# A change to a kernel

A Trainium2 kernel in raw Bass. Each change is traced through the code before it is run; then its result is given, and at the end why.

## The inputs

From the reference program:

~~~python
D_MODEL = 1024
BATCH = 1
SEQ = 256
DEPTH = 2
DEC_BATCH = 8
DEC_SEQ = 4
PAST_LEN = 2048
PAGE_SIZE = 128
N_MIXERS = 4
GROUP_W = D_MODEL // N_MIXERS
MIX_W = N_MIXERS * GROUP_W
HEAD_DIM = 64
N_HEADS = GROUP_W // HEAD_DIM
SSM_STATE = 64
SSM_GROUPS = 2
CONV_W = 4
D_FF = ((8 * D_MODEL // 3 + 127) // 128) * 128
CHUNK = 64
EPS = 1e-6
ROPE_BASE = 10000.0
RET_IN = 4 * GROUP_W
SSM_CONV_CH = GROUP_W + 2 * SSM_GROUPS * SSM_STATE
SSM_IN = GROUP_W + SSM_CONV_CH + N_HEADS
GDN_CONV_CH = 3 * GROUP_W
GDN_IN = GDN_CONV_CH + GROUP_W + 2 * N_HEADS
MLSTM_IN = 4 * GROUP_W + 2 * N_HEADS
IN_DIM = RET_IN + SSM_IN + GDN_IN + MLSTM_IN
kernel_name = "hymba_four_recurrent_group_decoder_step"
~~~

The reference program's inputs, by name, type and shape:

~~~text
x_prompt: float32 [1, 256, 1024]
x_sample: float32 [8, 4, 1024]
state_ret: float32 [2, 8, 4, 64, 64]
state_ssm: float32 [2, 8, 4, 64, 64]
state_ssm_conv: float32 [2, 8, 3, 512]
state_gdn: float32 [2, 8, 4, 64, 64]
state_gdn_conv: float32 [2, 8, 3, 768]
state_mlstm_C: float32 [2, 8, 4, 64, 64]
state_mlstm_n: float32 [2, 8, 4, 64]
state_mlstm_m: float32 [2, 8, 4]
w_in: float32 [2, 1024, 3860]
w_out: float32 [2, 1024, 1024]
norm_sandwich: float32 [2, 6, 1024]
ffn_w_gate: float32 [2, 2, 1024, 2816]
ffn_w_up: float32 [2, 2, 1024, 2816]
ffn_w_down: float32 [2, 2, 2816, 1024]
ret_norm: float32 [2, 256]
ssm_conv_w: float32 [2, 4, 512]
ssm_conv_b: float32 [2, 512]
ssm_dt_bias: float32 [2, 4]
ssm_A_log: float32 [2, 4]
ssm_D: float32 [2, 4]
ssm_norm: float32 [2, 256]
gdn_conv_w: float32 [2, 4, 768]
gdn_dt_bias: float32 [2, 4]
gdn_A_log: float32 [2, 4]
gdn_norm: float32 [2, 256]
mlstm_i_bias: float32 [2, 4]
mlstm_f_bias: float32 [2, 4]
mlstm_norm: float32 [2, 256]
~~~

## The kernel

This version passes the check below. Parts that the changes do not touch are left out, as marked.

~~~python
from contextlib import ExitStack
import numpy as np
import concourse.bass as bass
from concourse import mybir
F32 = mybir.dt.float32
F32R = mybir.dt.float32r
ALU = mybir.AluOpType
ACT = mybir.ActivationFunctionType
AX = mybir.AxisListType.X
P = 128
D = 1024
KT = D // P
# ... lines 13 to 17 left out
T = SEQ + NS
H, HD = 4, 64
# ... lines 20 to 39 left out
NPT = 30
# ... lines 41 to 47 left out
RING = 4
SLOT = KT * 256
DOWN = (8, 8, 6)
PAIRS = FT // 2
FFN_SLOTS = 2 * PAIRS + 4 * len(DOWN)
N_IN = len(BLOCKS)
POS_FFN = (0, FFN_SLOTS + N_IN + 4)
POS_IN = FFN_SLOTS
POS_OUT = POS_IN + N_IN
# ... lines 57 to 107 left out
    pos = np.concatenate([np.arange(SEQ), PAST + np.arange(NS) % LS]).astype(np.float32)
# ... lines 109 to 195 left out
def trunk_kernel(nc, I, O):
    ctx = ExitStack()
    with ctx:
# ... lines 199 to 204 left out
        def sem(name):
            if name not in named:
                named[name] = ctx.enter_context(nc.semaphore(name))
            return named[name]
# ... lines 209 to 212 left out
        big, bigR = sb2("big", [P, NPT, T])
        y, yR = sb2("y", [P, KT, T])
        ring, ringR = sb2("ring", [P, RING, SLOT])
# ... lines 216 to 284 left out
        aH, mH, urow = mrows[0:H, 0, :], mrows[0:H, 2, :], mrows[:, 1, :]
# ... lines 286 to 292 left out
        mm = sb("mm", [H, DEPTH, NB])
# ... lines 294 to 310 left out
        m_splitR = part(whighR[:, 1, :], 1024, 3, T)
# ... lines 312 to 339 left out
        ps = ctx.enter_context(nc.psum_tensor("ps", [P, 8, 512], F32))
# ... lines 341 to 382 left out
        QT = {"gdn": 0, "ssd": 11, "ret": 14, "ml": 22}
        KTL = {"gdn": 2, "ssd": 10, "ret": 16, "ml": 24}
        VTL = {"gdn": 4, "ssd": 8, "ret": 18, "ml": 26}
# ... lines 386 to 389 left out
        LOW = [VTL["ret"], VTL["ret"] + 1, VTL["ssd"], VTL["ssd"] + 1, VTL["gdn"], VTL["gdn"] + 1, QT["gdn"], QT["gdn"] + 1]
        def pair(ap, n0, n1):
            return ap[:, n0:n1, :].rearrange("p k t -> p (k t)")
        RAW = {m: big[:, VTL[m]:VTL[m] + 2, :] for m in MIX}
        SQ = {"gdn": sq[:, :, :], "ret": big[:, 16:18, :], "ssd": big[:, 10:12, :], "ml": big[:, 24:26, :]}
        RN = {"gdn": sg[:, :, :], "ret": big[:, 14:16, :], "ml": big[:, 6:8, :]}
        BANK1 = (2, 0, 3, 6)
        DOWN_BANK = (4, 5, 2, 3, 0, 1, 2, 3)
        DOWN_H = (8, 16, FT)
        def solve_rows(gq, a):
            return rows(gq if a == 0 else 1 - gq)
        def slot_of(m, b, a):
            return 2 * b + a if m == "ssd" else 2 * a + b
        def rows(b):
# ... lines 404 to 410 stand in the diff
        def high(pos):
            if pos == POS_OUT:
                return wout
            if POS_OUT < pos < POS_FFN[1]:
                return whighR[:, (pos - POS_OUT) % 2]
            return whead if pos in HEAD else whighR[:, pos % 2]
        w_in_s = [sem(f"weights_loaded_{s}") for s in range(RING)]
# ... lines 418 to 423 left out
        def used(l, pos):
            for f in range(2):
# ... lines 426 to 428 left out
                if 2 * PAIRS <= n < FFN_SLOTS:
# ... lines 430 to 432 left out
                    return sem("post_product_done"), l * 24 + 16 * f + 2 * mp + 2
            if pos < POS_OUT:
                return sem("proj_done"), l * NPT + 2 * (pos - POS_IN) + 2
            return sem("post_product_done"), l * 24 + 8 + 2 * (pos - POS_OUT) + 2
        def ring_pos(l, pos):
            s, i = pos % RING, pos // RING
            per = PER_SLOT - (1 if s == (POSITIONS - 1) % RING else 0)
# ... lines 440 to 443 left out
        def _(sp):
            def hold(s, v):
                sp.wait_ge(s, v)
                sp.sem_inc(sem("sp_held"), 1)
            def load(l, pos, rows, src, free=None):
                if free is None:
                    if pos >= RING:
                        free = used(l, pos - RING)
                    elif l:
                        free = used(l - 1, POSITIONS - RING + pos if pos < RING - 1 else POSITIONS - RING - 1)
                    else:
                        free = sem("y_done"), Y_CREDIT
                hold(*free)
                s = pos % RING
# ... lines 458 to 479 left out
            def mixer_states(l):
# ... lines 481 to 495 left out
                hold(sem("sadd_read"), when("sadd_read", l, "ret"))
# ... lines 497 to 499 left out
                hold(sem("sadd_read"), when("sadd_read", l, "gdn"))
                store_samples("s_gdn", SX["gdn"], sem("mixers_stored"))
                hold(sem("sadd_read"), when("sadd_read", l, "ssd"))
# ... lines 503 to 529 left out
        def _(pe):
            def mm(out, lhsT, rhs, start=True, stop=True, **k):
                return pe.matmul(out, lhsT, rhs, start=start, stop=stop, **k)
            def tr(out, in_):
                return pe.transpose(out, in_, ident[0:in_.shape[0], 0:in_.shape[0]])
            def hold(s, v):
                pe.wait_ge(s, v)
                pe.sem_inc(sem("pe_held"), 1)
            def slot_ready(l, pos, j=0):
                hold(sem("weights_split"), l * N_POS + pos + 1 + j * 4)
            hdnR = hdn[:, :, :].bitcast(F32R)
# ... lines 541 to 575 left out
            def product(out, pos, t, rows, xh, xl, start=True, stop=True, order=range(KT)):
                wl, wh = ringR[:, pos % RING], high(pos)
                cols = [slice(k * 256 + t * P, k * 256 + t * P + P) for k in range(rows)]
                for k in range(rows):
                    mm(out, wh[:, cols[k]], xh[:, k, :], start and k == 0, False)
                for k in range(rows):
                    mm(out, wl[:, cols[k]], xh[:, k, :], False, False)
                for k in range(rows):
                    g = mm(out, wh[:, cols[k]], xl[:, order[k], :], False, stop and k == rows - 1)
                return g
# ... lines 586 to 597 left out
            def ffn(l, f):
                post = 2 * f
                tile = l * 44 + f * 22
                def pair(pos, tile0, j):
                    for n, done in enumerate(("gate_done", "up_done")):
                        slot_ready(l, pos + n, j)
                        for t in range(2):
                            hold(sem("h_done" if n else "silu_done"), tile0 + t + 1)
                            product(ps[:, 2 * t + n, 0:T], pos + n, t, KT, hdnR, yR)\
# ... lines 607 to 616 left out
                for mp in range(4):
                    for part, nk in enumerate(DOWN):
                        if mp == 0:
                            hold(sem("h_done"), l * 44 + f * 22 + DOWN_H[part] + H_CREDIT)
                        slot_ready(l, pos + 3 * mp + part)
                        ks = slice(8 * part, 8 * part + nk)
                        for t in range(2):
                            m = 2 * mp + t
                            if part == 0:
                                hold(sem("y_done"), l * 24 + post * 8 + m + 1)
                            d = product(ps[:, DOWN_BANK[m], 0:T], pos + 3 * mp + part, t, nk, bigR[:, ks], lowR[:, ks],
                                        part == 0, part == 2)
                            if part == 2:
                                d.then_inc(sem("post_product_done"), 1)
                        if part < 2:
                            d.then_inc(sem("down_part_done"), 1)
            def norm_sums(l, post):
# ... lines 634 to 643 left out
                if more:
                    pe.wait_ge(sem("crossed"), n)
                    mm(ps[:, 5, 0:T], ones, prodB, False, True)
                    pe.wait_ge(sem("y_done"), n + Y_CREDIT)
# ... lines 648 to 655 left out
                ins.then_inc(sem(kind), 1)
# ... lines 657 to 670 stand in the diff
                return g
            def mixers(l):
                l1 = l + 1
                def tile(i):
                    hold(sem("proj_read"), l * NPT + i - 1)
# ... lines 676 to 681 stand in the diff
                    for n, (w, a) in enumerate(gate_parts):
# ... lines 683 to 696 left out
                def cumulated():
                    hold(sem("late_const_loaded"), 16)
                    hold(sem("proj_read"), l * NPT + 4)
# ... lines 700 to 809 left out
                def rotated():
                    hold(sem("x_level"), level_count(l, 1, 1, 6))
                    hold(sem("er_read"), l1)
                    hold(sem("proj_read"), l * NPT + RET_T + 4)
# ... lines 814 to 826 left out
                def turned():
# ... lines 828 to 831 left out
                    for c, (o, L) in enumerate(CH):
# ... lines 833 to 839 stand in the diff
                    hold(sem("m_rows_arg"), 2 * l1)
                    for a in range(2):
                        mm(ps[:, 5, 160 * a:160 * a + 160], pair_sel(PART["ml"], a), m_splitR[PART["ml"], 0, P:T])
# ... lines 843 to 852 left out
                    tiles = (KTL[m],) if m == "ssd" else (KTL[m], KTL[m] + 1)
# ... lines 854 to 870 left out
                def decay(m, c, bank):
                    if c < 2:
                        mm(ps[:, bank, :], identR, bc(negR, 1, 4), True, False)
                        for a in range(2):
                            h = slot_of(m, c, a)
                            out = ps[:, bank, :].rearrange("p (i a n) -> p i a n", i=2, a=2)[:, :, a, :]
                            row = m_splitR[PART[m], 2, 0:SEQ] if m == "ml" else cumR[m][:, 0:SEQ]
                            g = mm(out, head_sel(PART[m], h), row.rearrange("p (i n) -> p i n", i=2), False, a == 1)
                    else:
                        mm(ps[:, bank, 0:NS], identR, neg4R, True, False)
                        for h in range(H):
                            out = ps[toks(h), bank, 0:NS]
                            if m == "ml":
                                g = mm(out, C("nident", H)[:, h:h + 1].broadcast_to([H, NS]), mH[:, SEQ:T], False)
# ... lines 885 to 932 left out
                def old_values(c, banks):
                    if c == 1:
                        need("state_first", l, "gdn")
                        for a in range(2):
                            for b in range(2):
                                g = mm(ps[:, banks[b], a * HD:(a + 1) * HD], kb[rows(b), a, P:SEQ], S1["gdn"][rows(b), a, 0:HD])
                    else:
                        states_in(l1, "gdn")
                        need("qx_ready", l, "gdn")
                        for h in range(H):
                            for bp in range(4):
                                g = mm(ps[toks(h), banks[0], 0:HD], KQX[:, h, bp, :], SX["gdn"][:, bp, h, 0:HD],
                                       bp == 0, bp == 3)
                    mark(g, "old_values", l, c)
# ... lines 947 to 1005 left out
                def weights_sum(c, bank):
                    o, L = CH[c]
                    for t in range(2):
                        halves = [(2 * t, 0), (2 * t + 1, 1)]
                        place = {h: ps[rows(p), bank, t * L:(t + 1) * L] for h, p in halves}
                        for h, p in halves:
                            if c == 1:
                                mm(place[h], S1["ml"][rows(p), t, HD:HE].broadcast_to([HD, HD]), big[rows(p), QT["ml"] + t, P:SEQ],
                                   True, False)
                        for h, p in halves:
                            g = mm(place[h], ones[:, 0:HD], DT["ml"][:, p, c, t, :], c == 0, True)
                    for t in range(2):
                        g = mm(ps[:, bank, 256 + t * L:256 + (t + 1) * L], pair_sel(PART["ml"], t), m_splitR[PART["ml"], 1, o:o + L])
                    g.then_inc(sem("den_done"), 1)
# ... lines 1020 to 1046 left out
                def sums(m, banks):
                    need("out_squared", l, m)
                    if m == "ssd":
                        for n in range(2):
                            g = mm(ps[:, banks[0], 0:T], ones, SQ[m][:, n, :], n == 0, n == 1)
                    else:
                        for n in range(2):
                            g = mm(ps[:, banks[n], 0:T], bdones, SQ[m][:, n, :])
                    mark(g, "out_summed", l, m)
                def states_in(l1, m):
                    hold(sem("states_loaded_" + m), l1 * {"ssd": 64}.get(m, 128))
                def after(kind, *key):
                    need(kind, l, *key)
                first(l, 3 * l + 1, POS_IN, [[ps[:, 2 * n + t, 0:T] for t in range(2)] for n in range(2)],
                      ("proj_done", "proj_done"))
# ... lines 1062 to 1113 left out
                dups("gdn", 6)
                tile(28)
                corner_t()
# ... lines 1117 to 1124 stand in the diff
                new_values(0, 2)
                after("values_copied", "ret")
# ... lines 1127 to 1131 left out
                hold(sem("proj_read"), l1 * NPT)
                scores2("ret", 1)
                after("new_copied", 0)
# ... lines 1135 to 1142 stand in the diff
                after("probs_ready", "ret", 2)
# ... lines 1144 to 1148 left out
                dups("ret", 0)
# ... lines 1150 to 1153 left out
                old_values(2, (3,))
# ... lines 1155 to 1186 left out
                after("sadd_read", "ret")
                sums("ret", (0, 1))
# ... lines 1189 to 1192 left out
                dups("ssd", 7)
                after("out_root", "ret")
# ... lines 1195 to 1203 left out
                after("sadd_read", "gdn")
# ... lines 1205 to 1207 left out
                sums("gdn", (2, 3))
# ... lines 1209 to 1217 left out
                after("probs_ready", "ml", 1)
# ... lines 1219 to 1231 stand in the diff
                out("ml", 1, 4)
                state("ml", 1, 5)
                samples_back("ml", 1)
# ... lines 1235 to 1251 stand in the diff
                g = tr(ps[0:2, 7, 3 * P:4 * P], S1["ml"][:, :, HD:].rearrange("p a o -> p (a o)"))
                g.then_inc(sem("last_turned"), 1)
            for l in range(DEPTH):
                if l == 0:
                    norm_first()
# ... lines 1257 to 1269 stand in the diff
                norm_sums(l, 2)
            pe.wait_ge(sem("y_done"), 24 * DEPTH + Y_CREDIT)
# ... lines 1272 to 1277 left out
        def _(act):
# ... lines 1279 to 1284 left out
            act.sem_inc(sem("y_done"), Y_CREDIT)
# ... lines 1286 to 1294 left out
            def upper(l, pos, rows=KT, free=None, j=0):
# ... lines 1296 to 1299 left out
                A(high(pos)[:, 0:rows * 256], ring[:, s, 0:rows * 256], ACT.Copy)\
                    .then_inc(sem("weights_high"), 1)
            def next_upper(l, pos):
                if POS_OUT + 2 < pos < POS_FFN[1] + 2 and pos not in HEAD:
                    free = used(l, POS_OUT + 1 if pos < POS_FFN[1] else POS_OUT + 2)
                elif pos == POS_OUT + 2:
                    free = None
# ... lines 1307 to 1314 stand in the diff
                act.preload_act_table_set("natural_log_exp_and_others")
            def root(l, src, out, done):
# ... lines 1317 to 1331 stand in the diff
                root(l, ps[:, 4, 0:T], rrow[:, :], "rrow_ready")
# ... lines 1333 to 1337 left out
                upper_hdn(tr + 1)
            def products(l, post, ms):
                for m in ms:
                    g = gpost[:, l, post, m:m + 1]
                    n = l * 24 + post * 8 + m
                    act.wait_ge(sem("post_product_done"), n + 1)
                    if m >= 2:
                        act.wait_ge(sem("sums_added"), added(l, post, m) - 1)
                    src = ps[:, BANK1[m % 4] if post == 1 else DOWN_BANK[m], 0:T]
                    A(sq[:, m % 2, :], src, ACT.Square).then_inc(sem("squared"), 1)
                    A(y[:, m, :], src, ACT.Copy, scale=g).then_inc(sem("gained"), 1)
                    A(sg[:, m % 2, :], src, ACT.Square, scale=g).then_inc(sem("y_done"), 1)
            def ffn(l, f):
# ... lines 1351 to 1366 left out
                logs()
# ... lines 1368 to 1375 left out
                if f == 0:
                    next_upper(l, POS_IN)
# ... lines 1378 to 1385 left out
            def need(kind, l, *key):
                act.wait_ge(sem(kind), when(kind, l, *key))
            def mixers(l):
                l1 = l + 1
                def evacuate(i):
                    act.wait_ge(sem("proj_done"), l * NPT + i + 1)
                    src = ps[:, i if i < 4 else i % 2, 0:T]
                    if i in CONV_T:
                        ct = CONV_T.index(i)
                        A(big[:, i, 0:SEQ], src[:, 0:SEQ], ACT.Identity, bias=cbias[:, ct:ct + 1], scale=taps[:, ct, 3:4])
                        A(xP[:, ct, 3:], src[:, 0:SEQ], ACT.Copy)
                        g = A(xS[:, ct, :, 3:], src[:, SEQ:].rearrange("p (b t) -> p b t", t=LS), ACT.Copy)
                    elif i in (6, 7, 20, 21):
                        g = A(big[:, i, :], src, ACT.Silu)
                    elif i >= 28:
                        g = A(big[:, i, :], src, ACT.Tanh, scale=0.5)
                    elif i in (16, 17, 24, 25):
                        g = A(big[:, i, :], src, ACT.Copy, scale=HD ** -0.5)
                    else:
                        g = A(big[:, i, :], src, ACT.Copy)
                    g.then_inc(sem("proj_read"), 1)
                    if i % 2 and 1 < i < NPT - 3:
                        next_upper(l, POS_IN + (i + 3) // 2)
# ... lines 1409 to 1430 left out
                def qk_roots():
# ... lines 1432 to 1436 left out
                    A(sq[:, :, :], sq[:, :, :], ACT.Exp, scale=-0.5).then_inc(sem("qk_norms_read"), 1)
# ... lines 1438 to 1468 left out
                def x_copies():
                    act.wait_ge(sem("x_turned_first"), l * 2 + 1)
                    A(XX[:, :, :, 0, :, :].rearrange("p a c b n -> p a c (b n)"),
                      ps[:, 2:4, 0:GW].rearrange("p a (c n) -> p a c n", c=2), ACT.Copy).then_inc(sem("x_copied"), 1)
                    act.wait_ge(sem("x_turned_first"), l * 2 + 2)
                    A(XX2[:, 0, :], ps[:, 7, NS:2 * NS], ACT.Copy).then_inc(sem("x_copied"), 1)
# ... lines 1475 to 1484 left out
                def corner_ends():
                    act.wait_ge(sem("level_y"), level_count(l, 6))
                    for a in range(2):
                        g = A(at_full[0:HD, :, :, a, HD:P].rearrange("p b c n -> p c b n"),
                              ps[0:HD, 2 + a, GW:2 * GW].rearrange("p (c b n) -> p c b n", c=2, b=2), ACT.Copy, scale=-1.0)
                    g.then_inc(sem("corner_done"), 1)
# ... lines 1491 to 1522 left out
                def roots(m, banks):
                    need("out_summed", l, m)
                    if m == "ssd":
                        link(l, A(lnr[:, :], ps[:, banks[0], 0:T], ACT.Ln, bias=epsc[:, :], scale=1.0 / GW))
                        g = A(lnr[:, :], lnr[:, :], ACT.Exp, scale=-0.5)
                    else:
                        for n in range(2):
                            g = A(RN[m][:, n, :], ps[:, banks[n], 0:T], ACT.Ln, bias=epsc[:, :], scale=1.0 / HD)
                        link(l, g)
                        g = A(RN[m], RN[m], ACT.Exp, scale=-0.5)
                    mark(g, "out_root", l, m)
                def mixed_high(m):
# ... lines 1535 to 1538 left out
                    g = A(hdn[:, ot:ot + 2, :].bitcast(F32R), RAW[m], ACT.Copy)
                    mark(g, "mixed_high", l, m)
                def snat_copy(i, bank):
                    act.wait_ge(sem("snat_turned"), l * 2 + i + 1)
                    A(SX["ssd"][:, 2 * i:2 * i + 2, :, :].rearrange("p b h d -> p (b h d)"), ps[:, bank, :], ACT.Copy)\
                        .then_inc(sem("snat_read"), 1)
                def floors(c, bank):
# ... lines 1546 to 1548 left out
                    A(RN["ml"][:, :, o:o + L], ps[:, bank, 256:256 + 2 * L].rearrange("p (t n) -> p t n", t=2), ACT.Exp, scale=-1.0)\
# ... lines 1550 to 1553 left out
                def samples_decayed(pairs):
                    for bp in range(4)[pairs]:
                        for h in range(H):
                            v = SX["ml"][:, bp, h, :]
                            g = A(v, v, ACT.Copy, scale=decS[:, 48 + bp * H + h:49 + bp * H + h])
# ... lines 1559 to 1561 left out
                next_upper(l, POS_IN + 2)
# ... lines 1563 to 1570 left out
                logs()
# ... lines 1572 to 1577 left out
                decay_exps("gdn", 0, 4)
                decay_exps("gdn", 1, 5)
                evacuate(16)
                decay_exps("gdn", 2, 6)
# ... lines 1582 to 1594 left out
                evacuate(22)
                sample_silu(1)
# ... lines 1597 to 1610 stand in the diff
                first_state("ret", 4)
                act.wait_ge(sem("m_tok_done"), l1)
                A(er[:, 4:6, :], B(5, 2, 160), ACT.Exp).then_inc(sem("m_tok_read"), 1)
                decay_exps("ssd", 0, 6)
                decay_exps("ssd", 1, 7)
# ... lines 1616 to 1618 left out
                decay_exps("ssd", 2, 1)
# ... lines 1620 to 1622 left out
                A(cols[:, 8:9], cols[:, 8:9], ACT.Exp, scale=-1.0)
# ... lines 1624 to 1637 left out
                decay_exps("ml", 0, 4)
                decay_exps("ml", 1, 5)
                tokens_copy("ssd", 6)
                mixed_high("ret")
                decay_exps("ml", 2, 1)
# ... lines 1643 to 1647 left out
                upper(l, POS_OUT)
# ... lines 1649 to 1652 left out
                samples_decayed(slice(0, 2))
                floors(1, 6)
                act.wait_ge(sem("stored_ssd"), l1 * 64)
                upper(l, POS_OUT + 1)
                samples_decayed(slice(2, 4)).then_inc(sem("ml_decayed"), 1)
# ... lines 1658 to 1661 left out
            for l in range(DEPTH):
# ... lines 1663 to 1665 left out
                between(l, 0, POS_IN + 1)
                mixers(l)
                for i in (2, 3):
                    next_upper(l, POS_OUT + i)
# ... lines 1670 to 1679 left out
            for c, (o, L) in enumerate(CH):
                A(xtok_s[0:L, c, 0:512], ps[0:L, (0, 2, 5)[c], :], ACT.Copy).then_inc(sem("x_half_read"), 1)
# ... lines 1682 to 1685 left out
        def _(dve):
# ... lines 1687 to 1722 left out
            def lower(out, in_, high):
                return TT(out, in_, high, ALU.subtract)
            def lower_weights(l, pos, rows=KT, j=0):
                dve.wait_ge(sem("weights_high"), l * N_POS + pos + 1 + j * 4)
                n = rows * 256
                lower(ringR[:, pos % RING, 0:n], ring[:, pos % RING, 0:n], high(pos)[:, 0:n].bitcast(F32)).then_inc(sem("weights_split"), 1)
            def normed(tr, i, k):
                STT(y[:, k, :], x[:, k, :], gn[:, i // 6, i % 6, k:k + 1], r2row[:, :], ALU.mult, ALU.mult)\
                    .then_inc(sem("hdn_full"), 1)
            def low_halves(tr):
                for n in range(2):
                    ks = slice(4 * n, 4 * n + 4)
                    dve.wait_ge(sem("hdn_high"), tr * 8 + 4 * n + 4)
                    lower(yR[:, ks, :], y[:, ks, :], hdn[:, ks, :]).then_inc(sem("hdn_low"), 1)
            def norm_first():
# ... lines 1738 to 1745 stand in the diff
            def add_squares(l, p, m):
# ... lines 1747 to 1761 left out
                dve.wait_ge(sem("y_done"), n + 1 + Y_CREDIT)
# ... lines 1763 to 1769 left out
            def between(l, p, after):
# ... lines 1771 to 1779 left out
                for ks in ((k,) for k in range(KT)) if last else ((0,), (1,), (2, 3), (4, 5), (6, 7)):
                    n = len(ks)
                    ys, xs = (v[:, ks[0]:ks[0] + n, :] for v in (y, x))
                    link(l, TT(ys, ys, bc(rrow[:, :], 1, n), ALU.mult))
                    TT(xs, xs, ys, ALU.add).then_inc(sem("x_done"), n)
                    if not last:
                        if ks[0] == 0:
                            dve.wait_ge(sem("r2_ready"), tr + 2)
                        dve.wait_ge(sem("x_done"), KT * (tr + 1) + ks[-1] + 1)
                        for k in ks:
                            normed(tr + 1, 6 * l + 2 * p + 2, k)
                if not last:
                    low_halves(tr + 1)
                    lower_weights((tr + 1) // 3, after)
# ... lines 1794 to 1811 left out
            def ffn(l, f):
                base = POS_FFN[f]
                def hidden(i, tile, t):
                    dve.wait_ge(sem("silu_done"), i + 1 + H_CREDIT)
                    dve.wait_ge(sem("up_done"), i + 1)
                    h, hR, highR = (v[:, bass.ds(tile, 1), :].rearrange("p o t -> p (o t)")
                                    for v in (low, lowR, bigR))
# ... lines 1819 to 1850 left out
                elif l + 1 < DEPTH:
                    lower_weights(l + 1, 0)
                add_squares(l, 2 * f, KT - 2)
                add_squares(l, 2 * f, KT - 1)
                between(l, 2 * f, POS_IN + 1 if f == 0 else 1)
# ... lines 1856 to 1860 left out
            def need(kind, l, *key):
                dve.wait_ge(sem(kind), when(kind, l, *key))
            def mixers(l):
# ... lines 1864 to 1867 left out
                def weights(n):
                    lower_weights(l, POS_IN + n)
                def conv(ct):
                    i = CONV_T[ct]
                    dve.wait_ge(sem("proj_read"), l * NPT + i + 1)
# ... lines 1873 to 1879 left out
                def sample_conv(n):
                    c0, c1 = ((0, 6), (6, 10))[n]
                    dve.wait_ge(sem("proj_read"), l * NPT + CONV_T[c1 - 1] + 1)
# ... lines 1883 to 1894 left out
                    CP(last[:, c0:c1, 3:27].rearrange("p c (b j) -> p c b j", j=3), xS[:, c0:c1, :, LS:LS + 3])\
                        .then_inc(sem("last_ready"), 1)
# ... lines 1897 to 1927 left out
                def qk_normed():
                    dve.wait_ge(sem("qk_norms_read"), l1)
                    STT(big[:, 0:2, :], big[:, 0:2, :], HD ** -0.5, sg[:, :, :], ALU.mult, ALU.mult)
                    link(l, TT(big[:, 2:4, :], big[:, 2:4, :], sq[:, :, :], ALU.mult))
                    dve.wait_ge(sem("beta_rows_done"), l1)
                    TT(kb[:, :, :], big[:, 2:4, :], ps[:, 6:8, 0:T], ALU.mult).then_inc(sem("kb_ready"), 1)
                def spread_decays():
                    TT(Gx[:, 0:16].rearrange("p (a h) -> p a h", h=H), bc(G[0:NS, 2, 4:8], 1, 4),
# ... lines 1936 to 1938 left out
                def triangle():
                    dve.wait_ge(sem("gram_done"), l * 2 + 1)
                    need("decay_ready", l, "gdn", 1)
                    for b in range(2):
                        g = TT(at_full[:, b, :, :, :], B(2 + b, 2, 2, P), DT["gdn"][:, b, :, :, :], ALU.mult)
                    link(l, g)
                    for a in range(2):
                        for gq in range(2):
                            r = rows(gq)
                            g = TT(XX[solve_rows(gq, a), a, :, 1, :, :], at_full[r, :, :, a, gq * HD:(gq + 1) * HD].rearrange("p b c n -> p c b n"),
                                   bc(bc(level[r, 0, :], 1, 2), 1, 2), ALU.mult)
                    link(l, g)
                    for a in range(2):
                        g = TT(XX[:, a, :, 1, :, :], XX[:, a, :, 1, :, :], bc(bc(C("id64"), 1, 2), 1, 2), ALU.add)
                    g.then_inc(sem("xt_first"), 1)
                    dve.wait_ge(sem("gram_done"), l * 2 + 2)
                    need("decay_ready", l, "gdn", 2)
                    TT(at2[:, :], ps[:, 7, 0:NS], DT2["gdn"], ALU.mult).then_inc(sem("at2_ready"), 1)
                    dve.wait_ge(sem("at2_ready"), l1)
                    link(l, TT(XX2[:, 1, :], at2[:, :], level4[:, 0, :], ALU.mult))
                    TT(XX2[:, 1, :], XX2[:, 1, :], C("id32"), ALU.add).then_inc(sem("xt_first"), 1)
# ... lines 1960 to 1983 left out
                def m_rows():
# ... lines 1985 to 1988 left out
                    link(l, dve.tensor_tensor_scan(mH[:, :], C("reset", H), aH[:, :], 0.0, ALU.add, ALU.max))
                    TT(mR, mR, mH[:, :], ALU.add)
                    CP(mL[:, 0:SEQ].rearrange("p (c n) -> p c n", c=2), bc(mH[:, P - 1:SEQ:P], 2, P))
                    CP(mL[:, SEQ:].rearrange("p (b t) -> p b t", t=LS), bc(mH[:, SEQ + LS - 1::LS], 2, LS))
                    dve.memset(mPv[:, 0:P], 0.0)
                    CP(mPv[:, P:SEQ], mH[:, P - 1:P].broadcast_to([H, P]))
                    link(l, CP(mPv[:, SEQ:].rearrange("p (b t) -> p b t", t=LS), bc(mmc[:, :], 2, LS)))
                    TT(eI[:, :], mPv[:, :], mH[:, :], ALU.subtract)
                    TT(eD[:, :], mPv[:, :], mL[:, :], ALU.subtract).then_inc(sem("m_rows_arg"), 1)
                def m_lows():
                    dve.wait_ge(sem("m_rows_ready"), l1)
                    TT(m_splitR[NS:NS + H, 0:2, :], mrows[0:H, 0:2, :], m_splitR[0:H, 0:2, :].bitcast(F32), ALU.subtract)
                    STT(m_splitR[NS:NS + H, 2, :], mH, -1.0, m_splitR[0:H, 2, :].bitcast(F32), ALU.mult, ALU.subtract).then_inc(sem("m_rows_arg"), 1)
                def m_tokens(bank):
                    dve.wait_ge(sem("m_tok_done"), l1)
                    mtk = lambda n: ps[:, bank, 12 * n:12 * n + 12].rearrange("p (c h) -> p c h", h=H)
                    for r, cc in ((P, slice(0, 2)), (NS, slice(2, 3))):
# ... lines 2006 to 2055 left out
                def probs(m, banks):
                    for b in range(2):
                        need("scores_done", l, m, b)
                        if m != "ret":
                            need("decay_ready", l, m, b)
                        if m == "ret":
                            g = TT(DT[m][:, b, :, :, :], B(banks[b], 2, 2, P), bc(retD[:, b::2, :], 1, 2), ALU.mult)
                        elif m == "ssd":
                            g = TT(DT[m][:, b, :, :, :], bc(B(banks[b], 2, P), 2, 2), DT[m][:, b, :, :, :], ALU.mult)
                        else:
                            g = TT(DT[m][:, b, :, :, :], B(banks[b], 2, 2, P), DT[m][:, b, :, :, :], ALU.mult)
                        mark(g, "probs_ready", l, m, b)
# ... lines 2068 to 2079 left out
                def masked_queries(m, bank):
                    need("dup_done", l, m)
                    if m == "ml":
                        need("out_done", l, "ssd", 2)
                    g = TT(QX[m][:, :, :, :], bc(B(bank, H, NS), 2, 4), bc(bmask, 1, H), ALU.mult)
                    if m == "gdn":
                        g = TT(KQX[:, :, :, :], bc(B(bank, H, NS, off=P), 2, 4), bc(bmask, 1, H), ALU.mult)
                    mark(g, "qx_ready", l, m)
# ... lines 2088 to 2104 left out
                def sample_state(m):
                    w, banks = HW[m], BANKS[m]
                    need("sadd_done", l, m)
                    if m == "ml":
                        dve.wait_ge(sem("ml_decayed"), l1)
                    else:
                        need("samples_decayed", l, m)
                    for a in range(2):
                        if m == "ssd":
                            g = TT(Snat[:, a, :, :], Snat[:, a, :, :], B(banks[a], NB, HD), ALU.add)
                        else:
                            v = SX[m][:, :, 2 * a:2 * a + 2, 0:w]
                            p0, p1 = banks[2 * a:2 * a + 2]
                            new = ps[:, p0:p1 + 1:p1 - p0, 0:4 * w].rearrange("p h (n d) -> p n h d", n=4)
                            g = TT(v, v, new, ALU.add)
                    mark(g, "sadd_read", l, m)
# ... lines 2121 to 2150 left out
                def rooted(m):
                    need("out_root", l, m)
                    if m == "ssd":
                        nb = NORM[m]
                        for n in range(2):
                            g = STT(RAW[m][:, n, :], RAW[m][:, n, :], pcol[:, nb + n:nb + n + 1], lnr[:, :], ALU.mult, ALU.mult)
                    else:
                        g = TT(RAW[m], RAW[m], RN[m], ALU.mult)
                    mark(g, "mixed", l, m)
                def split(m):
                    need("mixed_high", l, m)
                    ot = OUT_T[m]
                    lo = LOW[ot]
                    mark(lower(bigR[:, lo:lo + 2, :], RAW[m], hdn[:, ot:ot + 2, :]), "mixed_ready", l, m)
# ... lines 2165 to 2186 left out
                conv(7)
                cumulated()
                qk_normed()
                weights(8)
                spread_decays()
                triangle()
                weights(9)
                conv(8)
                conv(9)
                mask(1)
                weights(10)
                update(1)
                sample_conv(1)
# ... lines 2200 to 2212 left out
                probs("gdn", (4, 5))
# ... lines 2214 to 2220 left out
                TT(qi[:, :, :], bc(big[:, QT["ssd"], P:T], 1, 2), er[:, 0:2, :], ALU.mult).then_inc(sem("qi_ready"), 1)
                masked_queries("gdn", 6)
                keys_in("ret", 4, 5)
                keys_in2("ret", 7)
                dve.wait_ge(sem("proj_read"), l1 * NPT)
                dve.wait_ge(sem("proj_done"), l1 * NPT)
                TS(big[:, 28:30, :], big[:, 28:30, :], 0.5, 0.5, ALU.mult, ALU.add)
                m_lows()
                probs("ret", (4, 5))
                probs2("ret", 1)
                decayed("ret")
                keys_in("ssd", 6, 7)
                m_tokens(0)
# ... lines 2234 to 2236 left out
                TS(VW2, V2["ssd"], cols[:, 3:4], None, ALU.mult).then_inc(sem("vw2_ready"), 1)
                masked_queries("ret", 0)
                ml_decays(0)
                residual(2, (3,))
                probs("ssd", (6, 7))
# ... lines 2242 to 2244 left out
                sample_state("ret")
# ... lines 2246 to 2249 left out
                rooted("ret")
                masked_queries("ssd", 7)
                sample_state("gdn")
# ... lines 2253 to 2257 left out
                TT(RAW["ssd"], RAW["ssd"], big[:, 12:14, :], ALU.mult).then_inc(sem("ssd_gated"), 1)
# ... lines 2259 to 2270 stand in the diff
                split("ssd")
                lower_weights(l, POS_OUT)
                divided(0, 3)
                tokens_divided(1)
# ... lines 2275 to 2277 left out
                lower_weights(l, POS_OUT + 1)
                gated("ml")
                rooted("ml")
                split("ml")
                sample_state("ml")
                dve.wait_ge(sem("last_turned"), l1)
                CP(nOut[0:16, :], ps[0:16, 7, 2 * P:3 * P])
                CP(nOut[32:34, :], ps[0:2, 7, 3 * P:4 * P])
                for n in range(3):
# ... lines 2287 to 2291 left out
            for l in range(DEPTH):
# ... lines 2293 to 2299 left out
                    norm_first()
# ... lines 2301 to 2307 stand in the diff
                    add_squares(l, 1, m)
                lower_weights(l, POS_FFN[1])
# ... lines 2310 to 2315 left out
        def _(pool):
            dma = pool.dma_start
            def hold(s, v):
                pool.wait_ge(s, v)
                pool.sem_inc(sem("pool_held"), 1)
# ... lines 2321 to 2350 left out
            for l in range(DEPTH):
# ... lines 2352 to 2366 left out
                def need(kind, *key):
                    hold(sem(kind), when(kind, l, *key))
# ... lines 2369 to 2388 left out
                hold(sem("proj_done"), l1 * NPT)
# ... lines 2390 to 2408 left out
                        S1["ml"][:, a, 0:HD]).then_inc(sem("rest_stored"), 16)
# ... lines 2410 to 2459 left out
~~~

## The check

Each version is built for the chip and then run in the instruction-level simulator with its race detector on. The run must end, and the outputs must be finite and agree with the reference within bounds. A version can fail by a data race, a semaphore race, a deadlock, NaN or inf, wrong values, a read of memory that it has not written, or a refusal by the build. The simulator fills memory that was never written with NaN and refuses most reads of bytes that still belong to an earlier tile. The race detector takes semaphore waits and drains, with what follows from them, as order. Queue order serves between TensorE's matmuls and transposes, except in the row-tile case below; on another engine it does not order a compute instruction's write after an earlier compute instruction's read, whatever the distance. It also counts as data races, when nothing orders them, two engines on one PSUM bank and 32-partition quadrant, reads included; two matmuls from different row tiles of one tiling mode into one bank and quadrant; and two Pool instructions in which different Q7 cores both read or both write the same 16 partitions, the cores being counted from each operand's start partition. A wait on an engine's compute instruction covers its earlier compute instructions. Most reads of SBUF or PSUM bytes last written under another tensor's name are refused, padding included.

## Change 1, to the kernel above

~~~diff
--- before.py
+++ after.py
@@ -404,7 +404,7 @@
             return slice(b * HD, (b + 1) * HD)
         def toks(h):
             return slice(h * NS, (h + 1) * NS)
-        BANKS = {"ret": (0, 1, 4, 5), "gdn": (0, 1, 2, 3), "ssd": (6, 7), "ml": (3, 6, 4, 5)}
+        BANKS = {"ret": (0, 1, 4, 5), "gdn": (0, 1, 2, 3), "ssd": (6, 7), "ml": (4, 5, 1, 7)}
         whead = bigR[:, 22:NPT, :].rearrange("p k t -> p (k t)")
         wout = bigR[:, 10:18, :].rearrange("p k t -> p (k t)")
         HEAD = (POS_FFN[0], POS_IN, POS_FFN[1])
@@ -657,14 +657,15 @@
             def need(kind, l, *key):
                 hold(sem(kind), when(kind, l, *key))
             def out_part(l, m, mixers):
-                wl, wh = ringR[:, POS_OUT % RING], high(POS_OUT)
+                pos, t = POS_OUT + m // 2, m % 2
+                wl, wh = ringR[:, pos % RING], high(pos)
                 bank = BANK1[m]
                 for x_ in mixers:
                     need("mixed_ready", l, x_)
                     if x_ == "ret":
                         hold(sem("y_done"), l * 24 + 8 + m + 1)
                     for k in (OUT_T[x_], OUT_T[x_] + 1):
-                        c = slice(k * 256 + m * P, k * 256 + m * P + P)
+                        c = slice(k * 256 + t * P, k * 256 + t * P + P)
                         mm(ps[:, bank, 0:T], wh[:, c], hdnR[:, k, :], x_ == "ret" and k == 0, False)
                         mm(ps[:, bank, 0:T], wl[:, c], hdnR[:, k, :], False, False)
                         g = mm(ps[:, bank, 0:T], wh[:, c], bigR[:, LOW[k], :], False, x_ == "ml" and k == KT - 1)
@@ -676,6 +677,18 @@
                     if i % 2 == 0:
                         slot_ready(l, POS_IN + i // 2)
                     product(ps[:, i % 2, 0:T], POS_IN + i // 2, i % 2, KT, hdnR, yR).then_inc(sem("proj_done"), 1)
+                def tile_first(i):
+                    hold(sem("proj_read"), l * NPT + i - 1)
+                    for k in range(KT):
+                        mm(ps[:, i % 2, 0:T], high(POS_IN + i // 2)[:, k * 256 + i % 2 * P:k * 256 + i % 2 * P + P],
+                           hdnR[:, k, :], k == 0, False)
+                def tile_rest(i):
+                    pos, c = POS_IN + i // 2, i % 2 * P
+                    for k in range(KT):
+                        mm(ps[:, i % 2, 0:T], ringR[:, pos % RING, k * 256 + c:k * 256 + c + P], hdnR[:, k, :], False, False)
+                    for k in range(KT):
+                        g = mm(ps[:, i % 2, 0:T], high(pos)[:, k * 256 + c:k * 256 + c + P], yR[:, k, :], False, k == KT - 1)
+                    g.then_inc(sem("proj_done"), 1)
                 def gates():
                     hold(sem("layer_params"), l1)
                     gate_parts = ((wghf[:, :].bitcast(F32R), hdnR), (wgfR, hdnR), (wghf[:, :].bitcast(F32R), yR))
@@ -833,7 +846,7 @@
                         g = tr(ps[0:H, 6, o:o + L], cum[0:L, c, 8:12])
                     g.then_inc(sem("a_turned"), 1)
                 def m_rows_back(bank):
-                    hold(sem("m_rows_ready"), l1)
+                    hold(sem("m_rows_ready"), 2 * l1)
                     for n, row in enumerate((mH, mL, eD)):
                         for c, (o, L) in enumerate(CH):
                             tr(ps[0:L, bank, (3 * n + c) * H:(3 * n + c) * H + H], row[:, o:o + L])
@@ -1117,8 +1130,9 @@
                 after("probs_ready", "gdn", 2)
                 hold(sem("ret_turned"), l1)
                 turn("ret", (0, 1), 4, 5)
-                tile(29)
+                tile_first(29)
                 corner_y()
+                tile_rest(29)
                 turn2("ret", 7)
                 hold(sem("corner_done"), l1)
                 after("keys_read", "gdn", 2)
@@ -1135,8 +1149,8 @@
                 state("gdn", 0, 3)
                 after("probs_ready", "ret", 1)
                 state("ret", 0, 4)
+                old_values(1, (2, 3))
                 m_rows_back(0)
-                old_values(1, (2, 3))
                 after("keys_read", "ssd", 0)
                 decay("ssd", 0, 6)
                 decay("ssd", 1, 7)
@@ -1219,13 +1233,13 @@
                 state("ml", 0, 4)
                 after("decay_ready", "ml", 2)
                 scores2("ml", 1)
+                after("sadd_read", "ssd")
+                weights_sum(0, 7)
                 after("out_root", "gdn")
-                sums("ssd", (2,))
+                out("ml", 0, 3)
                 hold(sem("ssd_state_read"), l1)
                 dups("ml", 0)
-                after("sadd_read", "ssd")
-                weights_sum(0, 7)
-                out("ml", 0, 3)
+                sums("ssd", (2,))
                 out_samples("ml", 1)
                 after("state_first", "ml")
                 weights_sum(1, 6)
@@ -1235,17 +1249,21 @@
                 slot_ready(l, POS_OUT)
                 after("out_root", "ssd")
                 after("qx_ready", "ml")
-                out_part(l, 0, ("ret", "gdn"))
+                out_part(l, 0, ("ret", "gdn", "ssd"))
+                out_part(l, 1, ("ret",))
                 sums("ml", (1, 7))
+                out_part(l, 1, ("gdn", "ssd"))
+                slot_ready(l, POS_OUT + 1)
                 after("raw_made", "ml", 1)
+                out_part(l, 2, ("ret", "gdn", "ssd"))
+                for m in range(3):
+                    out_part(l, m, ("ml",)).then_inc(sem("post_product_done"), 1)
+                after("out_root", "ml")
                 after("state_last", "ml")
                 sample_add("ml")
-                out_part(l, 0, ("ssd",))
-                out_part(l, 1, ("ret", "gdn", "ssd"))
-                for t in range(2):
-                    out_part(l, t, ("ml",)).then_inc(sem("post_product_done"), 1)
-                after("sadd_read", "ml")
-                hold(sem("last_ready"), 2 * l1)
+            def last_rows(l):
+                need("sadd_read", l, "ml")
+                hold(sem("last_ready"), 2 * (l + 1))
                 for t in range(NC):
                     g = tr(ps[0:27, (4, 5, 7)[t // 4], (t % 4) * P:(t % 4 + 1) * P], last[:, t, :])
                 tr(ps[0:16, 7, 2 * P:3 * P], Sx1[:, :, :, HD:].rearrange("p b h o -> p (b h o)"))
@@ -1257,13 +1275,14 @@
                 ffn(l, 0)
                 norm_sums(l, 0)
                 mixers(l)
-                for i in range(1, 4):
-                    slot_ready(l, POS_OUT + i)
-                    for t in range(2):
-                        m = 2 * i + t
-                        hold(sem("y_done"), l * 24 + 8 + m + 1)
-                        product(ps[:, BANK1[m % 4], 0:T], POS_OUT + i, t, KT, hdnR, bigR, order=LOW)\
-                            .then_inc(sem("post_product_done"), 1)
+                for m in range(3, KT):
+                    if m % 2 == 0:
+                        slot_ready(l, POS_OUT + m // 2)
+                    hold(sem("y_done"), l * 24 + 8 + m + 1)
+                    product(ps[:, BANK1[m % 4], 0:T], POS_OUT + m // 2, m % 2, KT, hdnR, bigR, order=LOW)\
+                        .then_inc(sem("post_product_done"), 1)
+                    if m == 3:
+                        last_rows(l)
                 hold(sem("last_read"), l + 1)
                 norm_sums(l, 1)
                 ffn(l, 1)
@@ -1307,8 +1326,8 @@
                 else:
                     free = used(l, pos - 2) if pos >= 2 and pos not in HEAD and pos - 2 not in HEAD else None
                 upper(l, pos, free=free)
-            def upper_hdn(tr):
-                for k in range(KT):
+            def upper_hdn(tr, ks=range(KT)):
+                for k in ks:
                     act.wait_ge(sem("hdn_full"), tr * 8 + k + 1)
                     A(hdn[:, k, :].bitcast(F32R), y[:, k, :], ACT.Copy).then_inc(sem("hdn_high"), 1)
             def logs():
@@ -1317,15 +1336,16 @@
                 link(l, A(lnr[:, :], src, ACT.Ln, bias=epsc[:, :], scale=1.0 / D))
                 A(out, lnr[:, :], ACT.Exp, scale=-0.5).then_inc(sem(done), 1)
             def norm_first():
+                logs()
                 for k in range(KT):
                     act.wait_ge(sem("x_done"), k + 1)
                     A(y[:, k, :], x[:, k, :], ACT.Square).then_inc(sem("x_squared"), 1)
                 next_upper(0, 0)
-                logs()
                 act.wait_ge(sem("norm_sum"), 1)
                 root(0, ps[:, 4, 0:T], r2row[:, :], "r2_ready")
+                upper_hdn(0, range(2))
                 next_upper(0, 1)
-                upper_hdn(0)
+                upper_hdn(0, range(2, KT))
             def between(l, post, after):
                 tr = 3 * l + post
                 act.wait_ge(sem("norm_sum"), tr + 2)
@@ -1597,14 +1617,14 @@
                 for i in range(23, 29):
                     evacuate(i)
                 corner_copies()
+                corner_ends()
                 evacuate(29)
-                logs()
-                corner_ends()
                 copy_values("ret", 5)
                 act.wait_ge(sem("m_rows_arg"), 2 * l1 - 1)
                 act.wait_ge(sem("proj_done"), l1 * NPT)
                 A(m_splitR[0:H, 0:2, :], mrows[0:H, 0:2, :], ACT.Copy)
-                A(m_splitR[0:H, 2, :], mH, ACT.Copy, scale=-1.0)
+                A(m_splitR[0:H, 2, :], mH, ACT.Copy, scale=-1.0).then_inc(sem("m_rows_ready"), 1)
+                logs()
                 A(eD[:, :], eD[:, :], ACT.Exp).then_inc(sem("m_rows_ready"), 1)
                 new_copy(0, 2)
                 first_state("gdn", 3)
@@ -1738,8 +1758,10 @@
                 lower_weights(0, 0)
                 dve.wait_ge(sem("norm_sum"), 1)
                 dve.wait_ge(sem("r2_ready"), 1)
+                for k in range(2):
+                    normed(0, 0, k)
                 CP(s0[:, :], ps[:, 4, 0:T])
-                for k in range(KT):
+                for k in range(2, KT):
                     normed(0, 0, k)
                 low_halves(0)
                 lower_weights(0, 1)
@@ -2259,12 +2281,12 @@
                 keys_in2("ml", 1)
                 last_state("ssd", 0)
                 probs("ml", (4, 5))
-                rooted("gdn")
+                sample_state("ssd")
                 dve.wait_ge(sem("ssd_state_turned"), l1)
                 CP(fin[:, :, :], B(0, 2, P, rows=HD)).then_inc(sem("ssd_state_read"), 1)
-                sample_state("ssd")
                 probs2("ml", 1)
                 decayed("ml")
+                rooted("gdn")
                 split("gdn")
                 rooted("ssd")
                 masked_queries("ml", 0)
@@ -2301,7 +2323,8 @@
                 ffn(l, 0)
                 mixers(l)
                 for i in range(2, 4):
-                    lower_weights(l, POS_OUT + i)
+                    if i == 3:
+                        lower_weights(l, POS_OUT + 3)
                     add_squares(l, 1, 2 * i - 4)
                     add_squares(l, 1, 2 * i - 3)
                 for m in range(4, KT):
~~~

### Trace

1. The hunks, in order.
- `BANKS["ml"]` becomes (4, 5, 1, 7).
- `out_part` takes its slot from `POS_OUT + m // 2` and its column from `t = m % 2`.
- New `tile_first` and `tile_rest` split one projection tile in PSUM bank `i % 2`.
- `m_rows_back` holds `m_rows_ready` at `2 * l1`.
- `tile(29)` is split around `corner_y()`.
- `old_values(1, (2, 3))` moves before `m_rows_back(0)`.
- The PE "ml" chunk 0 block is reordered (banks 7, 3, 0, 2).
- The PE tail does output tiles 0 to 2 by `out_part`; `sample_add("ml")` moves last; `last_rows` is split off.
- The PE product loop starts at m = 3 and calls `last_rows` after it.
- ACT: `upper_hdn` takes `ks`, `norm_first` is reordered, `corner_ends` precedes `evacuate(29)`, and `m_rows_ready` gains an increment.
- DVE: `norm_first` is reordered; `sample_state("ssd")` and `rooted("gdn")` move.
- DVE: `lower_weights(l, POS_OUT + 2)` is dropped from the loop, and no hunk adds it elsewhere.

2. Slot numbers. The printed counts (`tile = l * 44 + f * 22`, `DOWN = (8, 8, 6)`) give FT = 22, so PAIRS = 11 and FFN_SLOTS = 22 + 12 = 34. NPT = 30 tiles at two per slot give N_IN = 15. Then POS_IN = 34, POS_OUT = 49, the output slots are 49 to 52, and POS_FFN[1] = 34 + 15 + 4 = 53. The last slot is 86, which makes 87 slots a layer. Ring slots are 49 % 4 = 1, 50 % 4 = 2, 51 % 4 = 3, 52 % 4 = 0, 53 % 4 = 1.

3. How `weights_split` counts. DVE `lower_weights` waits `weights_high >= l * N_POS + pos + 1` and ends in `.then_inc(sem("weights_split"), 1)`. PE `slot_ready` holds `weights_split` at `l * N_POS + pos + 1`. The wait is a count: one increment per slot, in slot order. Before the change, DVE ran 49 and 50 inside `mixers`, 51 and 52 in `for i in range(2, 4)`, then 53 at `lower_weights(l, POS_FFN[1])`. After the change the printed loop is `if i == 3: lower_weights(l, POS_OUT + 3)`. Is slot 51 split elsewhere? The old loop already supplied that increment, so a further call in unchanged lines would have broken the count of the passing code. The diff adds none. Each layer therefore has one increment fewer.

4. Layer 0 by hand.
- After DVE `mixers(0)`, `weights_split` = 51 (slots 0 to 50).
- PE m = 3 is odd and takes no `slot_ready`. It uses slot 50, held earlier by `slot_ready(l, POS_OUT + 1)` at 51, which is met.
- PE m = 4 calls `slot_ready(0, 51)`, needing 52.
- DVE i = 2 runs `add_squares(0, 1, 0)` and `(0, 1, 1)`, which concern tiles 0 and 1 only.
- DVE i = 3 runs `lower_weights(0, 52)`, waiting `weights_high >= 53`, which is ACT's `upper(0, 52)`.
- ACT reaches it in `for i in (2, 3): next_upper(l, POS_OUT + i)`. For 52, `POS_OUT + 2 < pos < POS_FFN[1] + 2` gives `free = used(l, POS_OUT + 1)` = `post_product_done >= 8 + 2 + 2 = 12`, which is tile m = 3.
- The load of slot 52 is freed by `used(0, 48)`, `proj_done >= 30`, met long before.

None of these waits needs m = 4, so the split of 52 completes and the count becomes 52. PE starts m = 4 on slot 51.

5. What m = 4 and m = 5 read. `product` takes `wl = ringR[:, 3]` and `wh = high(51) = whighR[:, 0]`. Ring slot 3 was never reduced by `lower`, so it holds the full weights and not the low half. The sum is wh·xh + W·xh + wh·xl, about twice the right value. The bytes were written by the load, and order holds: the increment follows DVE's wait on `weights_high >= 53`, which covers ACT's earlier `upper(0, 51)`. The values are finite and wrong, and nothing stops the run at this point.

6. Does m = 6 get its slot? `slot_ready(0, 52)` needs `weights_split >= 53`, and the count is 52. The next DVE increment is `lower_weights(l, POS_FFN[1])`, slot 53. It stands after `for m in range(4, KT): add_squares(l, 1, m)`. In `add_squares` the printed wait is `dve.wait_ge(sem("y_done"), n + 1 + Y_CREDIT)`. ACT `products` increments `y_done` for tile m only after `act.wait_ge(sem("post_product_done"), n + 1)`, with `n = l * 24 + post * 8 + m`. For m = 6 that is `post_product_done >= 15`, the increment of PE's m = 6 product. The line defining `n` inside `add_squares` is left out, but the function consumes tile m's squares, which cannot exist before product m. The chain is:
- PE m = 6 waits for `weights_split` 53.
- That increment sits behind DVE `add_squares(0, 1, 6)`.
- That waits on ACT `products` for m = 6.
- That waits on PE m = 6.

DVE's queue is strict FIFO according to the Trainium skill, "PSUM — Partial Sum Buffer", and no other printed line increments `weights_split`. The cycle closes on every schedule, with the count stuck at 52.

7. Earlier places: `m_rows_ready`. There are now two ACT increments a layer. PE holds `2 * l1`, which is the `eD` exponential. DVE `m_lows` still waits `l1`. In layer 0, value 1 is the second `m_splitR` copy; `m_lows` reads `mrows`, `mH` and `m_splitR[0:H]`, and the wait covers both copies. In layer 1, `l1` = 2 is already met by layer 0's increments, so `m_lows` would race with ACT's copies. That lies beyond the stall of step 6.

8. `tile_first(29)` and `tile_rest(29)`. Tile 29 is odd, so the old `tile` had no `slot_ready` for it; slot 48 is held in `tile(28)`. The hold `proj_read >= l * NPT + 28` is kept. The group is in bank 1 with one start and one stop. `corner_ends` reads banks 2 and 3, which suggests `corner_y` writes there; its body is left out. ACT's `corner_ends` waits `level_y` from `corner_y`, which now precedes `tile_rest`, so the two orders agree.

9. `norm_first`. ACT's `root` reads bank 4 and DVE's `CP(s0, ps[:, 4, 0:T])` follows `r2_ready >= 1`, which covers that read. `upper_hdn(0, range(2))` waits `hdn_full` 1 and 2, produced by `normed` after `r2_ready` alone. `next_upper(0, 1)` needs nothing from later DVE work in the printed lines. The counts remain 8.

10. The "ml" reorder. `weights_sum(0, 7)` keeps `after("sadd_read", "ssd")`, and DVE now runs `sample_state("ssd")` earlier. `out("ml", 0, 3)` follows `after("out_root", "gdn")`, which frees banks 2 and 3 of `sums("gdn", (2, 3))`. `dups("ml", 0)` keeps `ssd_state_read` for bank 0. `sums("ssd", (2,))` is still after the `out_root` hold.

11. The tail banks. `out_part` uses BANK1 2, 0, 3 for m = 0, 1, 2. Bank 2 follows `out_root` "ssd", bank 0 follows `qx_ready` "ml", and bank 3 follows `raw_made` "ml" 1. For m = 0, 1 the columns equal the old ones; m = 2 takes slot 50, `t = 0`. `sample_add("ml")` on (4, 5, 1, 7) follows `out_root` "ml" (banks 1, 7) and `state_last` (bank 5). Product m = 3 writes bank 6 behind the same `raw_made` hold. `last_rows` keeps `sadd_read` and `last_ready`. The bodies of `out`, `divided` and `sample_add` are left out.

12. Ranking. The doubled tiles 4 and 5 of step 5 never reach a comparison, since the run does not end. The `m_lows` race belongs to layer 1 and is not reached. The printed lines show no race in layer 0's mixers, though left-out bodies leave a small chance of one. The cycle of step 6 is certain in layer 0. The forecast is a deadlock at `slot_ready(0, POS_OUT + 3)`.

Verdict before the run: it deadlocks (chance of passing: 2 in 100).

### Result

The version read memory that it had not written, or went out of bounds.

~~~text
RuntimeError: Attempt to read data for sbuf tensor ring_r_52 (id: 16) accessed memory that's potentially conflicting with
  - ring (line 201, 
~~~

## Trying a fix

Steps 3 and 5 found it: slot 51 is never split. The message, cut after `ring (line 201,`, is that read: `ringR` (`ring_r_52`) over bytes last written as `ring`. The loop must split slot 51 again. Step 7's `m_lows` count is mended too.

~~~diff
--- before.py
+++ after.py
@@ -2019,5 +2019,5 @@
                     TT(eD[:, :], mPv[:, :], mL[:, :], ALU.subtract).then_inc(sem("m_rows_arg"), 1)
                 def m_lows():
-                    dve.wait_ge(sem("m_rows_ready"), l1)
+                    dve.wait_ge(sem("m_rows_ready"), 2 * l1 - 1)
                     TT(m_splitR[NS:NS + H, 0:2, :], mrows[0:H, 0:2, :], m_splitR[0:H, 0:2, :].bitcast(F32), ALU.subtract)
                     STT(m_splitR[NS:NS + H, 2, :], mH, -1.0, m_splitR[0:H, 2, :].bitcast(F32), ALU.mult, ALU.subtract).then_inc(sem("m_rows_arg"), 1)
@@ -2324,6 +2324,5 @@
                 mixers(l)
                 for i in range(2, 4):
-                    if i == 3:
-                        lower_weights(l, POS_OUT + 3)
+                    lower_weights(l, POS_OUT + i)
                     add_squares(l, 1, 2 * i - 4)
                     add_squares(l, 1, 2 * i - 3)
~~~

Slot 51 gets its low half before product 4, and the count for slot 52 comes out. `last_rows` follows product 3, which needs no later split, so `last_turned` lets the vector engine reach the loop. The wait at 1 and 3 covers both `m_splitR` copies of each layer without waiting for the `eD` exponential. The remaining risk is a fault in the reordered "ml" banks, whose bodies are partly left out. Chance of passing: 84 in 100.

The patched version passed the check.

The run confirms that the two edits together pass the check; neither was tried alone, so the new `m_lows` count is not proven by itself, and the patched version was not run on a chip. It cures the fault: slot 51 gets its low half and the count comes right. It takes back the dropped line, and the split stands behind `last_turned`, so it cannot overlap product m = 3.

## Why change 1 failed

What decides the case is the check's stated rule: most reads of SBUF or PSUM bytes last written under another tensor's name are refused. The printed writer under the name `ringR` is `lower(ringR[:, pos % RING, 0:n], ...)`. Before the change, `lower_weights(l, POS_OUT + i)` at i = 2 protected the reads of tiles 4 and 5.

By the code a chip would be harmed too (not run): those tiles come out about doubled, then m = 6 hangs.

The trace in hindsight. Steps 2 to 4 recount correctly and find the dropped split. Step 5 went wrong at "nothing stops the run at this point"; its ground, "The bytes were written by the load, and order holds", is true but not enough. It checked who wrote the bytes and when, but not under which name.

The printed code shows two names, `ring, ringR = sb2("ring", ...)`. `upper` and `lower` read the loaded weights as `ring`, while `product` reads `ringR`. The line by which `load` writes the slot is left out. The cut message names both tensors but no slot; that the refused read is tile 4's follows from the dropped split. Step 5 itself noted that slot 3 "was never reduced by `lower`".

Step 12 inherited the error by ranking the cycle first. The cycle of step 6 follows from the code, but it is at m = 6, two tiles later, and was not reached. The `m_lows` race of step 7 also holds by the code; no run showed it, and the patched version waits there at `2 * l1 - 1`.

To carry over. When a change drops the instruction that rewrites a buffer under a second name (`ring` to `ringR`), find the first read under that name and under which name those bytes were last written. Rank that read against any later stall by its place in the program.
